# A change to a kernel

A Trainium2 kernel in raw Bass for eight cores. Each change is traced through the code before it is run; then its result is given, and at the end why.

## The inputs

From the reference program:

~~~python
D_MODEL = 2048
BATCH = 4
SEQ = 2048
DEPTH = 1
MEM_LEN = 256
HEAD_DIM = 128
NSA_HEADS = 8
NSA_KV_HEADS = 2
NSA_GROUP = NSA_HEADS // NSA_KV_HEADS
NSA_WIDTH = NSA_HEADS * HEAD_DIM
KV_WIDTH = NSA_KV_HEADS * HEAD_DIM
N_BRANCH = 3
CONV_WIDTH = D_MODEL - NSA_WIDTH
CONV_KERNEL = 31
CMP_LEN = 32
CMP_STRIDE = 16
SEL_BLK = 64
N_SEL = 16
WINDOW = 512
Q_BLOCK = 128
SEL_Q_CHUNK = 64
MEM_HEADS = 4
MEM_WIDTH = MEM_HEADS * HEAD_DIM
FFN_HIDDEN = -(-8 * D_MODEL // (3 * 256)) * 256
IN_SIZES = (NSA_WIDTH, KV_WIDTH, KV_WIDTH, KV_WIDTH, KV_WIDTH, KV_WIDTH, KV_WIDTH, N_BRANCH * NSA_HEADS, 2 * CONV_WIDTH)
IN_WIDTH = sum(IN_SIZES)
NEG_INF = -1e30
FORCE_BONUS = 1e3
kernel_name = 'hymba_nsa_conformer_hybrid_block'
def setup_inputs(seed: int = 0) -> dict:
    key = jax.random.key(seed)
    ks = jax.random.split(key, 40)
    f32 = jnp.float32
    def nrm(k, shape, scale):
        return jax.random.normal(k, shape, f32) * scale
    def gain(k, n):
        return 1.0 + 0.01 * jax.random.normal(k, (DEPTH, n), f32)
    L, dh = DEPTH, HEAD_DIM
    return {
        'x': nrm(ks[0], (BATCH, SEQ, D_MODEL), 1.0),
        'mem': nrm(ks[1], (BATCH, MEM_LEN, D_MODEL), 1.0),
        'norm_mix': gain(ks[2], D_MODEL),
        'w_in': nrm(ks[3], (L, D_MODEL, IN_WIDTH), D_MODEL ** -0.5),
        'gate_b': nrm(ks[4], (L, N_BRANCH * NSA_HEADS), 0.01),
        'q_norm': gain(ks[5], dh),
        'k_norm_cmp': gain(ks[6], dh),
        'k_norm_slc': gain(ks[7], dh),
        'k_norm_win': gain(ks[8], dh),
        'cmp_pos_k': nrm(ks[9], (L, CMP_LEN, dh), 0.1),
        'cmp_pos_v': nrm(ks[10], (L, CMP_LEN, dh), 0.1),
        'cmp_k_w1': nrm(ks[11], (L, CMP_LEN * dh, dh), (CMP_LEN * dh) ** -0.5),
        'cmp_k_w2': nrm(ks[12], (L, dh, dh), dh ** -0.5),
        'cmp_v_w1': nrm(ks[13], (L, CMP_LEN * dh, dh), (CMP_LEN * dh) ** -0.5),
        'cmp_v_w2': nrm(ks[14], (L, dh, dh), dh ** -0.5),
        'conv_w': nrm(ks[15], (L, CONV_KERNEL, CONV_WIDTH), CONV_KERNEL ** -0.5),
        'conv_b': nrm(ks[16], (L, CONV_WIDTH), 0.01),
        'conv_ln_g': gain(ks[17], CONV_WIDTH),
        'conv_ln_b': nrm(ks[18], (L, CONV_WIDTH), 0.01),
        'w_out': nrm(ks[19], (L, NSA_WIDTH + CONV_WIDTH, D_MODEL), (NSA_WIDTH + CONV_WIDTH) ** -0.5),
        'norm_mem_q': gain(ks[20], D_MODEL),
        'norm_mem_kv': gain(ks[21], D_MODEL),
        'w_mq': nrm(ks[22], (L, D_MODEL, MEM_WIDTH), D_MODEL ** -0.5),
        'w_mk': nrm(ks[23], (L, D_MODEL, MEM_WIDTH), D_MODEL ** -0.5),
        'w_mv': nrm(ks[24], (L, D_MODEL, MEM_WIDTH), D_MODEL ** -0.5),
        'mq_norm': gain(ks[25], dh),
        'mk_norm': gain(ks[26], dh),
        'w_mo': nrm(ks[27], (L, MEM_WIDTH, D_MODEL), MEM_WIDTH ** -0.5),
        'norm_ffn': gain(ks[28], D_MODEL),
        'w_gate': nrm(ks[29], (L, D_MODEL, FFN_HIDDEN), D_MODEL ** -0.5),
        'w_up': nrm(ks[30], (L, D_MODEL, FFN_HIDDEN), D_MODEL ** -0.5),
        'w_down': nrm(ks[31], (L, FFN_HIDDEN, D_MODEL), FFN_HIDDEN ** -0.5),
    }
~~~

## The kernel

This version passes the check below. Parts that the changes do not touch are left out, as marked.

~~~python
import numpy as np
import ml_dtypes
from contextlib import ExitStack
import concourse.bass as bass
import concourse.mybir as mybir
from concourse.bass_utils import run_bass_kernel_spmd
F32 = mybir.dt.float32
BF16 = mybir.dt.bfloat16
AF = mybir.ActivationFunctionType
ALU = mybir.AluOpType
NPBF = ml_dtypes.bfloat16
D = 2048
TQ = 1024
TC = 2048
NH = 8
# ... lines 16 to 22 left out
PV_NMIX, PV_NMQ, PV_NMKV, PV_NFFN = 0, 16, 32, 48
PV_QN, PV_KNC, PV_KNS, PV_KNW, PV_MQN, PV_MKN = 64, 65, 66, 67, 68, 69
PV_CB, PV_LNG, PV_LNB = 70, 78, 86
# ... lines 26 to 29 left out
NPV = PV_AB + 128
# ... lines 31 to 34 left out
NPH = 4
# ... lines 36 to 53 left out
WBLOCKS = _wblocks()
# ... lines 55 to 65 left out
def _add(d, tok):
    cur = d.get(tok.sem.id)
# ... lines 68 to 78 left out
class Eng:
# ... lines 80 to 91 left out
    def wait(self, tok):
# ... lines 93 to 96 left out
        if self.seen.get(tok.sem.id, 0) >= tok.val:
# ... lines 98 to 108 left out
class Scope:
# ... lines 110 to 112 left out
    def close(self):
        for off, n in self.blocks:
            self.K.arena_release(off, n)
        self.blocks = []
class Rot:
    def __init__(self, items):
        self.items = list(items)
        self.i = 0
    def next(self):
        it = self.items[self.i % len(self.items)]
        self.i += 1
        return it
class Kern:
# ... lines 126 to 130 left out
    def new_sem(self, name):
        self.nsem += 1
        return Sem(self.nc.alloc_semaphore(name=f"s{self.nsem}_{name}"))
    def buf(self, name):
        return Buf(name, self.fence)
    def free(self, bufs):
        for b in bufs:
            for t in b.w.values():
                _add(self.fence, t)
            for t in b.r.values():
                _add(self.fence, t)
# ... lines 142 to 156 left out
    def scope(self):
        return Scope(self)
    def tile(self, S, name, shape, dt, hi=False):
        esz = 4 if dt == F32 else 2
        nel = int(np.prod(shape[1:]))
        nb = (nel * esz + 63) // 64 * 64
        order = list(enumerate(self.afree))
        for i, (o, l) in (order[::-1] if hi else order):
            if l >= nb:
                if hi:
                    self.afree[i] = (o, l - nb)
                    o = o + l - nb
                else:
                    self.afree[i] = (o + nb, l - nb)
                if l == nb:
                    self.afree.pop(i)
                break
        else:
            raise RuntimeError(f"arena OOM allocating {name} {shape} ({nb}B); free={self.afree}")
        S.blocks.append((o, nb))
        self.apeak = max(self.apeak, o + nb)
        v = self.arena[:, o // 2:o // 2 + nel * esz // 2]
        if dt == F32:
            v = v.bitcast(F32)
        if len(shape) == 3:
            v = v.rearrange("p (a b) -> p a b", a=shape[1])
        elif len(shape) == 4:
            v = v.rearrange("p (a b c) -> p a b c", a=shape[1], b=shape[2])
        elif len(shape) == 5:
            v = v.rearrange("p (a b c d) -> p a b c d", a=shape[1], b=shape[2], c=shape[3])
        return v
    def _waits(self, E, r, w, pw):
# ... lines 189 to 215 left out
    def op(self, E, fn, r=(), w=(), pw=()):
        self._waits(E, r, w, pw)
        ins = fn()
        tok = E.issue(ins)
        self._upd(tok, r, w, pw)
        return tok
    def dma(self, Q, out, in_, r=(), w=(), pw=(), owner=None, **kw):
        self._waits(Q, r, w, pw)
        if owner is None:
            owner = (list(w) + list(pw) + list(r))[0]
        if owner.dsem is None:
            owner.dsem = self.new_sem("d" + owner.name)
        ins = Q.eng.dma_start(out=out, in_=in_, **kw)
        owner.dcnt += 16
        ins.then_inc(owner.dsem.h, 16)
        tok = Tok(owner.dsem, owner.dcnt, None)
        self._upd(tok, r, w, pw)
        return tok
    def mark(self, name):
        self.marks.append((name, self.PE.nins, self.ACT.nins, self.DVE.nins))
    def build(self):
# ... lines 237 to 246 left out
        self.xo = dr("xo", [D, TQ])
# ... lines 248 to 253 left out
        self.PE = Eng(self, nc.tensor, "pe", is_pe=True)
        self.ACT = Eng(self, nc.scalar, "act")
        self.DVE = Eng(self, nc.vector, "dve")
        self.POOL = Eng(self, nc.gpsimd, "pool")
        self.SP = Eng(self, nc.sync, "sp")
        PE, ACT, DVE, POOL, SP = self.PE, self.ACT, self.DVE, self.POOL, self.SP
        op, dma = self.op, self.dma
        self.arena_init()
        psum = es.enter_context(nc.psum_tensor("psum", [128, 4096], F32))
        self.bank = []
        self.bankb = []
# ... lines 265 to 268 left out
        bank, bankb = self.bank, self.bankb
        G = self.scope()
        pvec = self.tile(G, "pvec", [128, NPV], F32)
        pvb = self.buf("pvec")
        cid = self.tile(G, "cid", [128, 256], BF16)
        cidb = self.buf("cid")
        eps = self.tile(G, "eps", [128, 8], F32)
        epsb = self.buf("eps")
        dma(SP, pvec[:, :], self.pvec_d, w=[pvb])
        dma(SP, cid[:, :], self.cbf_d[:, CB_ID:CB_ID + 256], w=[cidb])
        op(DVE, lambda: nc.vector.memset(eps[:, 0:1], 1e-6), w=[epsb])
        op(DVE, lambda: nc.vector.memset(eps[:, 1:2], 1e-5), pw=[epsb])
        op(DVE, lambda: nc.vector.tensor_scalar(out=eps[:, 2:3], in0=pvec[:, PV_QN:PV_QN + 1], scalar1=DH ** -0.5, scalar2=None, op0=ALU.mult), r=[pvb], pw=[epsb])
        op(DVE, lambda: nc.vector.tensor_scalar(out=eps[:, 3:4], in0=pvec[:, PV_MQN:PV_MQN + 1], scalar1=DH ** -0.5, scalar2=None, op0=ALU.mult), r=[pvb], pw=[epsb])
        ident = cid[:, 0:128]
        ones = cid[:, 128:256]
        epsm = self.tile(G, "epsm", [128, 128], BF16)
        epsmb = self.buf("epsm")
        op(DVE, lambda: nc.vector.memset(epsm[:, :], 1e-6), w=[epsmb])
        op(DVE, lambda: nc.vector.memset(eps[:, 4:5], 1e-12), pw=[epsb])
        NSLOT = 6
        wslot = [self.tile(G, f"wslot{i}", [128, 4096], BF16) for i in range(NSLOT)]
        wslotb = [self.buf(f"wslot{i}") for i in range(NSLOT)]
# ... lines 292 to 304 stand in the diff
        self.wheld = []
        def wget():
            i = self.wcur
            self.wcur += 1
# ... lines 309 to 325 stand in the diff
        wg = self.tile(G, "wg", [128, 16, 24], BF16)
        wgb = self.buf("wg")
        w2 = self.tile(G, "w2", [128, 2, 128], BF16)
        w2b = self.buf("w2")
        kmnT = self.tile(G, "kmnT", [128, 4, 256], BF16)
        kmnTb = [self.buf(f"kmnT{h}") for h in range(4)]
        vm = self.tile(G, "vm", [128, 2, 512], BF16)
        vmb = self.buf("vm")
        rot_proj = Rot([0, 1, 2, 3])
        rot_ssq = Rot([4, 5])
        rot_tr = Rot([6, 7])
        self.flip = 0
        def evac_engine():
            self.flip ^= 1
            return ACT if self.flip else DVE
        def copy_op(E, out, in_, r, w=(), pw=()):
            if E is ACT:
                return op(ACT, lambda: nc.scalar.copy(out=out, in_=in_), r=r, w=w, pw=pw)
            return op(E, lambda: E.eng.tensor_copy(out=out, in_=in_), r=r, w=w, pw=pw)
        def sq_bufs(S, n):
            return [self.tile(S, f"sqx{j}", [128, 4, n], BF16) for j in range(2)], [self.buf(f"sqx{j}") for j in range(2)]
        def fm_sumsq(sqs, src, srcbufs, n, si, halves=1):
            sqx, sqxb = sqs
            def sq(k4):
                j = k4 % 2
                dst = sqx[j][:, :, 0:n]
                if halves > 1:
                    dst = dst.rearrange("p k (h t) -> p h k t", h=halves)
# ... lines 354 to 363 left out
        sqt = [self.tile(G, f"sqt{j}", [128, 512], BF16) for j in range(2)]
        sqtb = [self.buf(f"sqt{j}") for j in range(2)]
# ... lines 366 to 368 left out
        def pnorm(psi, n, gain_ap, gain_bufs, dst, dstb, extra=None):
# ... lines 370 to 401 left out
        A = self.scope()
        KnT = self.tile(A, "KnT", [128, 4, TC], BF16)
        KnTb = [[self.buf(f"KnT{i}_{c}") for c in range(4)] for i in range(4)]
        Vaug = self.tile(A, "Vaug", [128, 16, 4, NV], BF16)
        Vaugb = [self.buf(f"Vaug{i}") for i in range(16)]
# ... lines 407 to 470 left out
        n1.pop(0)()
        sched = {0: n1}
        n2, n3 = xnorm_steps(2), xnorm_steps(3)
        for i_, st in enumerate(n2):
            sched.setdefault(6 + i_, []).append(st)
# ... lines 476 to 480 left out
        for pair in ((0, 1), (2, 3)):
            for k_, (c0, kind) in enumerate(kvblocks):
                if pair[0] == 0:
                    kvw.append(wget())
                for c in pair:
                    kv_block(c, kind, k_, both=(k_ == 0))
                    for st in sched.get(sec, []):
                        st()
                    sec += 1
                if pair[0] == 2:
# ... lines 491 to 497 stand in the diff
        cbf = self.tile(A, "cbf", [128, CB_ID], BF16)
        cbb = self.buf("cbf")
        dma(SP, cbf[:, :], self.cbf_d[:, 0:CB_ID], w=[cbb])
        op(DVE, lambda: nc.vector.tensor_copy(out=Vaug[:, 0:2, :, 128:129].rearrange("p a b o -> p (a b) o"), in_=cbf[:, CB_REAL:CB_REAL + 1].unsqueeze(1).broadcast_to([128, 8, 1])), r=[cbb], w=Vaugb[0:2])
        MH = self.scope()
        hmT = self.tile(MH, "hmT", [128, 16, 256], BF16)
        hmTb = [self.buf(f"hmT{k}") for k in range(16)]
        rm = self.tile(MH, "rm", [128, 256], F32)
        rmb = self.buf("rm")
        sqm = sq_bufs(MH, 256)
        dma(POOL, hmT[:, :, :], self.memk.rearrange("p (k t) -> p k t", k=16), w=hmTb, owner=hmTb[0])
        own = lambda tc: (lambda kc: H[:, 1, 2 * tc:2 * tc + 2, kc, :])
        ownb = lambda tc: (lambda kc: [hTb[2 * tc][kc], hTb[2 * tc + 1][kc]])
        self.mark("q_proj")
        msi = rot_tr.next()
        msteps = fm_sumsq(sqm, lambda k4: hmT[:, k4 * 4:(k4 + 1) * 4, :], lambda k4: hmTb[k4 * 4:(k4 + 1) * 4], 256, msi)
        def mfin():
            fm_rstd(msi, 256, rm, rmb)
            for k in range(16):
                op(DVE, lambda: nc.vector.scalar_tensor_tensor(out=hmT[:, k, :], in0=hmT[:, k, :], scalar=pvec[:, PV_NMKV + k:PV_NMKV + k + 1], in1=rm[:, :], op0=ALU.mult, op1=ALU.mult), r=[rmb, pvb], w=[hmTb[k]])
# ... lines 518 to 567 left out
        kcmpb = self.buf("kcmpT")
        vcaug = self.tile(A, "vcaug", [128, 2, NVC], BF16)
        vcaugb = self.buf("vcaug")
# ... lines 571 to 582 left out
        def compress_steps(kind):
            st = {}
            def mm(g):
# ... lines 586 to 595 left out
                src = kcvcT[:, kind * 2 + g, :, :]
# ... lines 597 to 611 left out
        for j4 in range(4):
# ... lines 613 to 618 left out
            for cc in range(2):
                ch = j4 * 2 + cc
                for seg in range(3):
# ... lines 622 to 636 left out
                    op(DVE, lambda: nc.vector.tensor_tensor(out=hv, in0=ph(bank[pa][:, 0:n]), in1=sgv, op=ALU.mult), r=[bankb[pa], rttb[j]], pw=[hglub[ch]])
            for i_ in iab:
                wrel_i(i_)
        flush(0)
        P1.close()
        self.free([b for l in hTb for b in l] + [htailb, gtmpb])
        CK.close()
        self.free(kcvcb + [posbfb, posbb] + h1b)
        self.mark("attn")
        XS = self.scope()
        X = self.tile(XS, "X", [128, 8, 4, 288], BF16, hi=True)
        Xb = self.buf("X")
        for f in range(NPH):
            for s_ in range(4):
                dma(SP, X[f * 32:(f + 1) * 32, :, s_, :], hglu[s_ * 32:(s_ + 1) * 32, :, f, :, :].rearrange("p c s u -> p c (s u)"), r=hglub, pw=[Xb], owner=Xb)
        AT = self.scope()
        M = self.tile(AT, "selM", [128, 16, 512], BF16)
        Mb = self.buf("selM")
        bonus = self.tile(AT, "bonus", [128, 4, 32], F32)
# ... lines 656 to 667 stand in the diff
        oc0b = [self.buf(f"oc0_{j}") for j in range(2)]
        ocb = [self.tile(AT, f"ocb{j}", [128, 4, 128], BF16) for j in range(2)]
        ocbb = [self.buf(f"ocb{j}") for j in range(2)]
        rot_ocb = Rot([0, 1])
        rot_tmp = Rot([0, 1])
        imp = self.tile(AT, "imp", [128, 4, 32], F32)
        impb = self.buf("imp")
        sc2 = self.tile(AT, "sc2", [128, 4, 32], F32)
        sc2b = self.buf("sc2")
        m8 = self.tile(AT, "m8", [128, 16], F32)
        m8b = self.buf("m8")
        selbf = self.tile(AT, "selbf", [128, 4, 32], BF16)
        selbfb = self.buf("selbf")
        selT = self.tile(AT, "selT", [128, 512], BF16)
        selTb = self.buf("selT")
        scrb = [self.buf(f"scr{g}") for g in range(2)]
        rdt = [self.tile(AT, f"rd{j}", [128, 8], F32) for j in range(4)]
        rdb = [self.buf(f"rd{j}") for j in range(4)]
        rot_rd = Rot([0, 1, 2, 3])
# ... lines 687 to 708 left out
        def finish(b0, nv, h, tc, br, oc, ocbuf, mode, dst=None, dstb=None):
# ... lines 710 to 714 left out
            if br == 0:
                op(DVE, lambda: nc.vector.tensor_scalar(out=rv, in0=O[:, :, :, 128], scalar1=1e-30, scalar2=None, op0=ALU.max), r=ob, w=[rdb[rj]])
                op(DVE, lambda: nc.vector.reciprocal(out=rd[:, 0:4], in_=rd[:, 0:4]), w=[rdb[rj]])
            else:
                op(DVE, lambda: nc.vector.reciprocal(out=rv, in_=O[:, :, :, 128]), r=ob, w=[rdb[rj]])
            op(DVE, lambda: nc.vector.tensor_tensor(out=rd[:, 4:8], in0=rd[:, 0:4], in1=gates[:, tc * 4:tc * 4 + 4, h * 3 + br], op=ALU.mult), r=[gatesb], w=[rdb[rj]])
            f = rd[:, 4:8].rearrange("p (b j) -> p b j", b=2).unsqueeze(3).broadcast_to([128, 2, 2, 128])
            if mode == "first":
                op(DVE, lambda: nc.vector.tensor_tensor(out=oc[:, :, :].rearrange("p (b j) n -> p b j n", b=2), in0=O[:, :, :, 0:128], in1=f, op=ALU.mult), r=ob + [rdb[rj]], w=[ocbuf])
            else:
                tj = rot_tmp.next()
                op(DVE, lambda: nc.vector.tensor_tensor(out=rtt[tj][:, :].rearrange("p (b j n) -> p b j n", b=2, j=2), in0=O[:, :, :, 0:128], in1=f, op=ALU.mult), r=ob + [rdb[rj]], w=[rttb[tj]])
                ocf = oc[:, :, :].rearrange("p j n -> p (j n)")
                if mode == "add":
                    op(DVE, lambda: nc.vector.tensor_tensor(out=ocf, in0=ocf, in1=rtt[tj][:, :], op=ALU.add), r=[rttb[tj]], w=[ocbuf])
                else:
                    op(DVE, lambda: nc.vector.tensor_tensor(out=dst[:, :, :].rearrange("p j n -> p (j n)"), in0=ocf, in1=rtt[tj][:, :], op=ALU.add), r=[rttb[tj], ocbuf], w=[dstb])
# ... lines 732 to 747 stand in the diff
                    if jobs[done][3] and done == n - L:
                        break
                    jobs[done][1](pjs[done])
                    done += 1
                for it in list(later):
                    it[0] -= 1
                    if it[0] <= 0:
                        later.remove(it)
                        it[1]()
            assert done == len(jobs)
            while later:
                later.pop(0)[1]()
        jobs = []
        def cmp_job(g, h, tc, oc, ocbuf, post=None):
            nv = NVC if tc == 1 else NV
            st = {}
            def sc():
                st["b0"] = rot_O.next()
                si = rot_S.next()
                op(PE, lambda: nc.tensor.matmul(bank[si][:, :], lhsT=kcmpT[:, g, :], rhs=qnT[:, h, tc * 512:(tc + 1) * 512], start=True, stop=False), r=[kcmpb, qnTb[h][tc]], w=[bankb[si]])
# ... lines 768 to 772 left out
            def pvf(pj):
# ... lines 774 to 776 left out
                if tc == 1:
# ... lines 778 to 780 left out
                    src = acc_view(b0, nv)[:, :, :, 129:161]
# ... lines 782 to 790 left out
        def branch_jobs(g, h, tc, br, oc, ocbuf):
# ... lines 792 to 797 left out
            for n_, dl in enumerate(dls):
# ... lines 799 to 813 left out
                def mask(pj, dl=dl, j0=j0):
                    pvw = Pt[pj][:, j0 * 128:512]
                    if win:
                        if dl == 4:
                            op(DVE, lambda: nc.vector.tensor_tensor(out=pvw, in0=pvw, in1=WIN[:, j0 * 128:512], op=ALU.mult), r=[cbb], w=[Ptb[pj]])
                    elif tc == 0 or dl == 0:
                        pass
                    else:
                        md = mdiag(dl, j0)
                        if md is not None:
                            p4 = pvw.rearrange("p (b j n) -> p b j n", j=2, n=128) if j0 == 0 else pvw.rearrange("p (j n) -> p j n", n=128)
                            op(DVE, lambda: nc.vector.tensor_tensor(out=p4, in0=p4, in1=md, op=ALU.mult), r=[Mb], w=[Ptb[pj]])
                        else:
                            for j in range(j0, 4):
                                pw_ = Pt[pj][:, j * 128:(j + 1) * 128]
                                op(DVE, lambda: nc.vector.tensor_tensor(out=pw_, in0=pw_, in1=M[:, qts[j] - dl, j * 128:(j + 1) * 128], op=ALU.mult), r=[Mb], w=[Ptb[pj]])
                def pvf(pj, dl=dl, j0=j0, n_=n_, last=last):
                    b0 = st["b0"]
                    vs = (2 if win else 0) + g
                    pv(pj, j0, b0, lambda j: Vaug[:, qts[j] - dl, vs, :], lambda j: [Vaugb[qts[j] - dl]], NV, n_ == 0, last)
                    if last:
                        if win:
                            finish(b0, NV, h, tc, 2, oc, ocbuf, "add")
                        else:
# ... lines 838 to 844 stand in the diff
                                copy_op(evac_engine(), catA[:, h, tc * 512:(tc + 1) * 512].rearrange("p (f n) -> p f n", f=NPH), tv[:, 0:512].rearrange("p (n f) -> p f n", f=NPH), r=[bankb[tb2]], w=[catTb[h][tc]])
                            later.append([9, outT])
                jobs.append((sc, pvf, mask, n_ == 0))
        def topk(g):
            op(DVE, lambda: nc.vector.tensor_tensor(out=imp[:, :, :], in0=imp[:, :, :], in1=bonus[:, :, :], op=ALU.add), r=[bonusb], w=[impb])
            def one(j):
                op(DVE, lambda: nc.vector.max(out=m8[:, 0:8], in_=imp[:, j, :]), r=[impb], w=[m8b])
                op(DVE, lambda: nc.vector.match_replace(out=sc2[:, j, :], in_to_replace=m8[:, 0:8], in_values=imp[:, j, :], imm_value=-3.0e38), r=[impb, m8b], w=[sc2b])
                op(DVE, lambda: nc.vector.max(out=m8[:, 8:16], in_=sc2[:, j, :]), r=[sc2b], w=[m8b])
                op(DVE, lambda: nc.vector.tensor_scalar(out=selbf[:, j, :], in0=imp[:, j, :], scalar1=m8[:, 15:16], scalar2=None, op0=ALU.is_ge), r=[impb, m8b], w=[selbfb])
# ... lines 855 to 861 stand in the diff
                copy_op(DVE, selT[0:32, :], tbv[0:32, 0:512], r=[bankb[tb]], w=[selTb])
                dma(SP, self.selscr[g], selT[0:32, :], r=[selTb], w=[scrb[g]])
                for b_ in range(2):
                    row = self.selscr[g][b_:b_ + 1, :]
                    src = bass.AP(tensor=row.tensor, offset=row.offset, ap=[[0, 64], [1024, 16], [1, 512]])
                    dma(SP, M[b_ * 64:(b_ + 1) * 64, :, :], src, r=[scrb[g]], w=[Mb] if b_ == 0 else [], pw=[] if b_ == 0 else [Mb], owner=Mb)
            later.append([11, mbuild])
        for g in range(2):
            c1 = lambda hl: cmp_job(g, 4 * g + hl, 1, oc1[hl], oc1b[hl], post=(lambda g=g: topk(g)) if hl == 3 else None)
            c1(0)
            for hl in range(4):
                h = 4 * g + hl
                o_, ob_ = oc0[hl % 2], oc0b[hl % 2]
                cmp_job(g, h, 0, o_, ob_)
                branch_jobs(g, h, 0, 2, o_, ob_)
                c1(1 if hl == 0 else 3) if hl < 2 else None
                branch_jobs(g, h, 0, 1, o_, ob_)
                c1(2) if hl == 0 else None
            for hl in range(4):
                branch_jobs(g, 4 * g + hl, 1, 2, oc1[hl], oc1b[hl])
            for hl in range(4):
# ... lines 883 to 903 stand in the diff
        stat_bank = {(0, 0): 4, (0, 1): 5, (1, 0): 6, (1, 1): 7}
        mean = [self.tile(CV, f"mean{t}", [128, 512], F32) for t in range(2)]
        meanb = [self.buf(f"mean{t}") for t in range(2)]
        rstd = [self.tile(CV, f"rstd{t}", [128, 512], F32) for t in range(2)]
        rstdb = [self.buf(f"rstd{t}") for t in range(2)]
        t1 = [self.tile(CV, f"t1_{j}", [128, 512], F32) for j in range(2)]
        t1b = [self.buf(f"t1_{j}") for j in range(2)]
        def ln_prep(tc):
            sb0, sb1 = stat_bank[(tc, 0)], stat_bank[(tc, 1)]
            mn, rs, mb, rb_ = mean[tc], rstd[tc], meanb[tc], rstdb[tc]
            op(DVE, lambda: nc.vector.tensor_scalar(out=mn[:, :], in0=bank[sb0][:, :], scalar1=1.0 / 1024, scalar2=None, op0=ALU.mult), r=[bankb[sb0]], w=[mb])
            op(DVE, lambda: nc.vector.tensor_tensor(out=rs[:, :], in0=mn[:, :], in1=mn[:, :], op=ALU.mult), r=[mb], w=[rb_])
            op(DVE, lambda: nc.vector.scalar_tensor_tensor(out=rs[:, :], in0=bank[sb1][:, :], scalar=1.0 / 1024, in1=rs[:, :], op0=ALU.mult, op1=ALU.subtract), r=[bankb[sb1]], w=[rb_])
            op(ACT, lambda: nc.scalar.activation(out=rs[:, :], in_=rs[:, :], func=AF.Ln, bias=eps[:, 1:2]), r=[epsb], w=[rb_])
# ... lines 918 to 930 stand in the diff
            def mm():
                for kind in range(2):
# ... lines 933 to 979 stand in the diff
            return acc
# ... lines 981 to 1002 stand in the diff
        xsq = [self.tile(M, f"xsq{j}", [128, 512], BF16) for j in range(3)]
        xsqb = [self.buf(f"xsq{j}") for j in range(3)]
        rot_xsq = Rot([0, 1, 2])
        rot_o2 = Rot([0, 1, 2, 3, 4, 5])
        pend = []
        for j in range(4):
            wB, wBb = wget()
            iB = self.wheld[-1]
            for tc in range(2):
# ... lines 1012 to 1031 stand in the diff
        msx = [self.tile(M2, f"msx{t}", [128, 512], BF16) for t in range(2)]
        msxb = [self.buf(f"msx{t}") for t in range(2)]
        for tc in range(2):
            op(ACT, lambda: nc.scalar.activation(out=msx[tc][:, :], in_=bank[ms_bank[tc]][:, :], func=AF.Copy, scale=1.0 / D), r=[bankb[ms_bank[tc]]], w=[msxb[tc]])
        qmnT = self.tile(M2, "qmnT", [128, 4, TQ], BF16)
        qmnTb = [[self.buf(f"qmnT{h}_{t}") for t in range(2)] for h in range(4)]
        omT = self.tile(M2, "omT", [128, 4, TQ], BF16)
        omTb = [[self.buf(f"omT{h}_{t}") for t in range(2)] for h in range(4)]
        Pm = [self.tile(M2, f"Pm{j}", [128, 2, 512], BF16) for j in range(2)]
        Pmb = [[self.buf(f"Pm{j}_{m}") for m in range(2)] for j in range(2)]
        rlm = [self.tile(M2, f"rlm{j}", [128, 512], F32) for j in range(2)]
        rlmb = [self.buf(f"rlm{j}") for j in range(2)]
        h3T, h3Tb = h2T, h2Tb
        wmq = [wget(), wget()]
        wmo = [wget(), wget()]
        rot_pj = Rot([0, 1])
        rot_sc = Rot([2, 3])
        rot_mi = Rot([0, 1])
        def mq(h, tc):
            wt, wb = wmq[h // 2]
            psi = rot_pj.next()
            for kc in range(16):
                op(PE, lambda: nc.tensor.matmul(bank[psi][:, :], lhsT=wt[:, kc, (h % 2) * 128:(h % 2 + 1) * 128], rhs=h2T[tc][kc // 4][:, kc % 4, :], start=(kc == 0), stop=(kc == 15)), r=[wb, h2Tb[tc][kc]], w=[bankb[psi]])
            pnorm(psi, 512, eps[:, 3:4], [epsb], qmnT[:, h, tc * 512:(tc + 1) * 512], qmnTb[h][tc], extra=(msx[tc][:, :], msxb[tc]))
        def ma_s(h, tc):
            j = rot_mi.next()
            for mt in range(2):
                si = rot_sc.next()
                op(PE, lambda: nc.tensor.matmul(bank[si][:, :], lhsT=kmnT[:, h, mt * 128:(mt + 1) * 128], rhs=qmnT[:, h, tc * 512:(tc + 1) * 512], start=True, stop=True), r=[kmnTb[h], qmnTb[h][tc]], w=[bankb[si]])
                op(ACT, lambda: nc.scalar.activation(out=Pm[j][:, mt, :], in_=bank[si][:, :], func=AF.Exp), r=[bankb[si]], w=[Pmb[j][mt]])
            return j
        def ma_o(h, tc, j):
            ob, lb = 6, 7
            for mt in range(2):
                op(PE, lambda: nc.tensor.matmul(bank[lb][:, :], lhsT=ones, rhs=Pm[j][:, mt, :], start=(mt == 0), stop=(mt == 1)), r=[Pmb[j][mt], cidb], w=[bankb[lb]])
            for mt in range(2):
                op(PE, lambda: nc.tensor.matmul(bank[ob][:, :], lhsT=vm[:, mt, h * 128:(h + 1) * 128], rhs=Pm[j][:, mt, :], start=(mt == 0), stop=(mt == 1)), r=[Pmb[j][mt], vmb], w=[bankb[ob]])
            op(ACT, lambda: nc.scalar.activation(out=rlm[j][:, :], in_=bank[lb][:, :], func=AF.Ln), r=[bankb[lb]], w=[rlmb[j]])
            op(ACT, lambda: nc.scalar.activation(out=rlm[j][:, :], in_=rlm[j][:, :], func=AF.Exp, scale=-1.0), w=[rlmb[j]])
            op(DVE, lambda: nc.vector.tensor_tensor(out=omT[:, h, tc * 512:(tc + 1) * 512], in0=bank[ob][:, :], in1=rlm[j][:, :], op=ALU.mult), r=[bankb[ob], rlmb[j]], w=[omTb[h][tc]])
        rot_mo = Rot([0, 1, 2, 3])
        r3 = [self.tile(M3, f"r3_{t}", [128, 512], F32) for t in range(2)]
# ... lines 1074 to 1080 stand in the diff
            st_ = {}
            for n in range(6):
                if n < 4:
                    mq(n, tc)
                if n >= 2:
                    ma_o(n - 2, tc, st_[n - 2])
                flush(0)
                if 1 <= n <= 4:
                    st_[n - 1] = ma_s(n - 1, tc)
                for _ in range(4):
                    if h3:
                        h3.pop(0)()
            if tc == 1:
                wrel(2)
            pend = []
            for d in range(16):
                psi = rot_mo.next()
# ... lines 1098 to 1122 left out
        for jb in range(22):
# ... lines 1124 to 1126 left out
            for tc in range(2):
                for cc in range(2):
# ... lines 1129 to 1134 left out
                    if jb == 0 and tc == 0:
                        for _ in range(8):
                            h3.pop(0)()
                    sj = rot_sgt.next()
                    op(ACT, lambda: nc.scalar.activation(out=sgt[sj][:, :], in_=bank[pg][:, :], func=AF.Silu), r=[bankb[pg]], w=[sgtb[sj]])
                    op(DVE, lambda: nc.vector.tensor_tensor(out=actT[aj][:, cc, tc * 512:(tc + 1) * 512], in0=bank[pu][:, :], in1=sgt[sj][:, :], op=ALU.mult), r=[bankb[pu], sgtb[sj]], w=[actTb[aj][cc][tc]])
            wrel(2, newest=True)
            wdt, wdb = wget()
            dheld.append((aj, wdt, wdb))
            if jb % 2 == 0:
                continue
            for d in range(16):
                for tc in range(2):
                    psi = rot_mo.next()
                    n_ = 0
                    for (a_, wd_, wdb_) in dheld:
                        for cc in range(2):
                            op(PE, lambda: nc.tensor.matmul(bank[psi][:, :], lhsT=wd_[:, cc, d * 128:(d + 1) * 128], rhs=actT[a_][:, cc, tc * 512:(tc + 1) * 512], start=(n_ == 0), stop=(n_ == 3)), r=[wdb_, actTb[a_][cc][tc]], w=[bankb[psi]])
                            n_ += 1
# ... lines 1154 to 1160 stand in the diff
        self.mark("out")
        for sem, val in self.outtoks:
            SP.eng.wait_ge(sem.h, val)
        return nc
def _bf(a):
    return np.ascontiguousarray(a.astype(np.float32)).astype(NPBF)
def _own_pos():
    n = np.arange(TQ)
    return 512 * (n // 256) + 256 + n % 256
def _consts(s):
    first_real = 0 if s == 1 else 256
    slopes = 2.0 ** (-(np.arange(NH) + 1.0))
# ... lines 1173 to 1231 left out
def _conv_taps(I):
    cw = np.asarray(I["conv_w"], np.float32)[0].reshape(31, 8, 4, 32)
# ... lines 1234 to 1300 left out
~~~

## The check

Each version is built for the chip and then run in the instruction-level simulator with its race detector on. The run must end, and the outputs must be finite and agree with the reference within bounds. A version can fail by a data race, a semaphore race, a deadlock, NaN or inf, wrong values, a read of memory that it has not written, or a refusal by the build. The simulator fills memory that was never written with NaN and refuses most reads of bytes that still belong to an earlier tile.

## Change 1, to the kernel above

~~~diff
--- before.py
+++ after.py
@@ -292,13 +292,20 @@
         self.wq = []
         self.wnext_issue = 0
         self.wreleased = set()
+        self.wfree = list(range(NSLOT))
+        self.wslot_of = {}
+        self.lent = (4, 5)
+        conv0 = [b[0][0] for b in WBLOCKS].index("conv")
         def wissue(upto=10 ** 9):
             while self.wnext_issue < min(upto, len(self.wq)):
                 i = self.wnext_issue
-                if i >= NSLOT and (i - NSLOT) not in self.wreleased:
+                ok = [s for s in self.wfree if i < conv0 or s not in self.lent]
+                if not ok:
                     break
                 n_ = self.wq[i][0] * self.wq[i][1]
-                s_ = i % NSLOT
+                s_ = ok[0]
+                self.wfree.remove(s_)
+                self.wslot_of[i] = s_
                 dma(POOL, wslot[s_][:, 0:n_], self.wall[i, :, 0:n_], w=[wslotb[s_]])
                 self.wnext_issue += 1
         self.wcur = 0
@@ -309,17 +316,20 @@
             wissue()
             assert i < self.wnext_issue, "weight block not issuable: too many blocks held"
             self.wheld.append(i)
-            s_ = i % NSLOT
+            s_ = self.wslot_of[i]
             shp = self.wq[i]
             return wslot[s_][:, 0:shp[0] * shp[1]].rearrange("p (k n) -> p k n", k=shp[0]), wslotb[s_]
         def wrel_i(i):
             self.wheld.remove(i)
             self.wreleased.add(i)
+            self.wfree.append(self.wslot_of[i])
             wissue()
         def wrel(n=None, newest=False):
             n = len(self.wheld) if n is None else n
             for _ in range(n):
-                self.wreleased.add(self.wheld.pop(-1 if newest else 0))
+                i = self.wheld.pop(-1 if newest else 0)
+                self.wreleased.add(i)
+                self.wfree.append(self.wslot_of[i])
             wissue()
         kvblocks = [(C_KC, "kc"), (C_VC, "vc"), (C_KSL, "ksl"), (C_KW, "kw"), (C_VSL, "vsl"), (C_VW, "vw")]
         self.wq = [shp for _, shp in WBLOCKS]
@@ -491,7 +501,8 @@
                     wrel(1)
         S0.close()
         self.free(sq0[1] + rxb + [b for l in hTb for b in l])
-        qnT = self.tile(A, "qnT", [128, NH, TQ], BF16)
+        CT = self.scope()
+        qnT = self.tile(CT, "qnT", [128, NH, TQ], BF16)
         qnTb = [[self.buf(f"qnT{h}_{c}") for c in range(2)] for h in range(NH)]
         gates = self.tile(A, "gates", [128, 8, 24], F32)
         gatesb = self.buf("gates")
@@ -656,12 +667,11 @@
         bonusb = self.buf("bonus")
         dma(SP, bonus[:, :, :], self.bonus_d.rearrange("p (i n) -> p i n", i=4), w=[bonusb])
         NP_ = 8
-        Pt = [self.tile(AT, f"Pt{j}", [128, 512], BF16) for j in range(NP_)]
-        Ptb = [self.buf(f"Pt{j}") for j in range(NP_)]
+        Pt = [self.tile(AT, f"Pt{j}", [128, 512], BF16) for j in range(NP_ - 2)] + sqt
+        Ptb = [self.buf(f"Pt{j}") for j in range(NP_ - 2)] + sqtb
         rot_P = Rot(range(NP_))
         rot_S = Rot([0, 1, 6])
         rot_O = Rot([2, 4])
-        rot_T = Rot([7])
         oc1 = [self.tile(AT, f"oc1_{j}", [128, 4, 128], F32) for j in range(4)]
         oc1b = [self.buf(f"oc1_{j}") for j in range(4)]
         oc0 = [self.tile(AT, f"oc0_{j}", [128, 4, 128], F32) for j in range(2)]
@@ -732,16 +742,72 @@
             return rj
         HG.close()
         self.free(hglub)
-        CT = self.scope()
-        catA = self.tile(CT, "catA", [128, 8, TQ], BF16, hi=True)
-        catTb = [[self.buf(f"catT{c}_{t}") for t in range(2)] for c in range(16)]
+        catA = qnT
+        catTb = qnTb + [[self.buf(f"catT{c}_{t}") for t in range(2)] for c in range(8)]
+        assert all(i in self.wfree for i in self.lent)
+        self.free([wslotb[i] for i in self.lent])
+        CV = self.scope()
+        cvp_ = [wslot[i][:, :].bitcast(F32).rearrange("p (c t) -> p c t", c=2) for i in self.lent]
+        cvp_ += [self.tile(CV, f"cv{j}", [128, 2, TQ], F32) for j in range(2)]
+        cvx = lambda ch, tc: cvp_[ch // 2][:, ch % 2, tc * 512:(tc + 1) * 512]
+        cvb_ = [[self.buf(f"cv{c}_{t}") for t in range(2)] for c in range(8)]
+        stg = [self.tile(AT, f"stg{j}", [128, 512], F32) for j in range(2)]
+        stgb = [self.buf(f"stg{j}") for j in range(2)]
+        xres = [[None, None] for _ in range(16)]
+        xrb = [[None, None] for _ in range(16)]
+        xorder = [(4 * j + dd, tc) for j in range(4) for tc in range(2) for dd in range(4)]
+        def xres_load(d, tc):
+            xres[d][tc] = self.tile(G, f"xres{d}_{tc}", [128, 512], F32, hi=True)
+            xrb[d][tc] = self.buf(f"xres{d}_{tc}")
+            dma(SP, xres[d][tc], self.xo[d * 128:(d + 1) * 128, tc * 512:(tc + 1) * 512], w=[xrb[d][tc]])
+        cst = {}
+        def conv_mm(n, m0, m1):
+            cp, s_ = n // 4, n % 4
+            for q in range(m0, m1):
+                b2, m = q // 9, q % 9
+                bi = 2 * n + b2
+                if bi % 3 == 0 and m == 0:
+                    if cst:
+                        wrel_i(cst["i"])
+                    cst["w"] = wget()
+                    cst["i"] = self.wheld[-1]
+                cw, cwb = cst["w"]
+                Xv = X[:, 2 * cp + b2, s_, :].rearrange("p (s u) -> p s u", s=4)
+                op(PE, lambda: nc.tensor.matmul(bank[7][:, b2 * 256:(b2 + 1) * 256], lhsT=cw[:, bi % 3, m * 128:(m + 1) * 128], rhs=Xv[:, :, m:m + 64], start=(m == 0 and b2 == 0), stop=(m == 8), skip_group_check=True), r=[cwb, Xb], w=[bankb[7]])
+        def conv_evac(n):
+            cp, s_ = n // 4, n % 4
+            j = n % 2
+            copy_op(evac_engine(), stg[j][:, :], bank[7][:, :], r=[bankb[7]], w=[stgb[j]])
+            for f in range(NPH):
+                dst = cvp_[cp][s_ * 32:(s_ + 1) * 32, :, :].rearrange("p c (t f n) -> p c t f n", t=2, f=NPH)[:, :, :, f, :]
+                src = stg[j][f * 32:(f + 1) * 32, :].rearrange("p (c t n) -> p c t n", c=2, t=2)
+                dma(SP, dst, src, r=[stgb[j]], pw=[b for c in range(2) for b in cvb_[2 * cp + c]], owner=stgb[j])
+        def conv_end():
+            wrel_i(cst["i"])
+            XS.close()
+            self.free([Xb])
+            for d, tc in xorder[0:9]:
+                xres_load(d, tc)
+        fill = []
+        for n in range(16):
+            for q in range(0, 18, 3):
+                fill.append(lambda n=n, q=q: conv_mm(n, q, q + 3))
+            fill.append(lambda n=n: conv_evac(n))
+            fill.append(lambda: None)
+        fill.append(conv_end)
         later = []
         def run_jobs(jobs, L=5, D=3):
             pjs = []
             done = 0
+            F0, F1 = 36, len(jobs) - 16
+            nf = len(fill)
+            emitted = 0
             for n in range(len(jobs) + L + 2):
                 if n < len(jobs):
                     pjs.append(jobs[n][0]())
+                while fill and n >= F0 and emitted < nf * (n - F0 + 1) / (F1 - F0):
+                    fill.pop(0)()
+                    emitted += 1
                 if 0 <= n - D < len(jobs) and jobs[n - D][2] is not None:
                     jobs[n - D][2](pjs[n - D])
                 while done < len(jobs) and done <= n - L:
@@ -838,7 +904,7 @@
                             cj = rot_ocb.next()
                             finish(b0, NV, h, tc, 1, oc, ocbuf, "last", ocb[cj], ocbb[cj])
                             def outT():
-                                tb2 = rot_T.next()
+                                tb2 = rot_S.next()
                                 tv = bank[tb2].bitcast(BF16)
                                 for j in range(4):
                                     op(PE, lambda: nc.tensor.transpose(out=tv[:, j * 128:(j + 1) * 128], in_=ocb[cj][:, j, :], identity=ident), r=[ocbb[cj], cidb], w=[bankb[tb2]])
@@ -855,7 +921,7 @@
             for j in range(4):
                 later.append([1 + 2 * j, lambda j=j: one(j)])
             def mbuild():
-                tb = rot_T.next()
+                tb = rot_S.next()
                 tbv = bank[tb].bitcast(BF16)
                 for j in range(4):
                     op(PE, lambda: nc.tensor.transpose(out=tbv[0:32, j * 128:(j + 1) * 128], in_=selbf[:, j, :], identity=ident), r=[selbfb, cidb], w=[bankb[tb]])
@@ -883,21 +949,13 @@
                 branch_jobs(g, 4 * g + hl, 1, 1, oc1[hl], oc1b[hl])
         run_jobs(jobs)
         AT.close()
-        self.free([bonusb, impb, sc2b, m8b, selbfb, selTb, Mb] + Ptb + oc1b + oc0b + ocbb + rdb)
+        self.free([bonusb, impb, sc2b, m8b, selbfb, selTb, Mb] + Ptb[0:NP_ - 2] + oc1b + oc0b + ocbb + rdb + stgb)
         A.close()
-        self.free([b for l in KnTb for b in l] + Vaugb + [b for l in qnTb for b in l] + [gatesb, kcmpb, vcaugb, cbb])
-        self.mark("conv")
-        CV = self.scope()
-        xres = [None, None]
-        xrb = [[None, None] for _ in range(16)]
-        def xres_load(tc):
-            xres[tc] = self.tile(G, f"xres{tc}", [128, 16, 512], F32, hi=(tc == 0))
-            for d in range(16):
-                xrb[d][tc] = self.buf(f"xres{d}_{tc}")
-                dma(SP, xres[tc][:, d, :], self.xo[d * 128:(d + 1) * 128, tc * 512:(tc + 1) * 512], w=[xrb[d][tc]])
-        xres_load(0)
-        cv = self.tile(CV, "cv", [128, 8, TQ], F32)
-        cvb_ = [[self.buf(f"cv{c}_{t}") for t in range(2)] for c in range(8)]
+        self.free([b for l in KnTb for b in l] + Vaugb + [gatesb, kcmpb, vcaugb, cbb])
+        self.mark("w_out")
+        for d, tc in xorder[9:]:
+            xres_load(d, tc)
+        catB = self.tile(CT, "catB", [128, 8, TQ], BF16)
         cvs = [self.tile(CV, f"cvs{j}", [128, 2, 512], BF16) for j in range(2)]
         cvsb = [self.buf(f"cvs{j}") for j in range(2)]
         rot_cvs = Rot([0, 1])
@@ -918,13 +976,12 @@
             op(ACT, lambda: nc.scalar.activation(out=rs[:, :], in_=rs[:, :], func=AF.Exp, scale=-0.5), w=[rb_])
         def ln_chunk(tc, ch):
             j = ch % 2
-            op(DVE, lambda: nc.vector.scalar_tensor_tensor(out=t1[j][:, :], in0=cv[:, ch, tc * 512:(tc + 1) * 512], scalar=pvec[:, PV_CB + ch:PV_CB + ch + 1], in1=mean[tc][:, :], op0=ALU.add, op1=ALU.subtract), r=[cvb_[ch][tc], meanb[tc], pvb], w=[t1b[j]])
+            op(DVE, lambda: nc.vector.scalar_tensor_tensor(out=t1[j][:, :], in0=cvx(ch, tc), scalar=pvec[:, PV_CB + ch:PV_CB + ch + 1], in1=mean[tc][:, :], op0=ALU.add, op1=ALU.subtract), r=[cvb_[ch][tc], meanb[tc], pvb], w=[t1b[j]])
             op(DVE, lambda: nc.vector.tensor_tensor(out=t1[j][:, :], in0=t1[j][:, :], in1=rstd[tc][:, :], op=ALU.mult), r=[rstdb[tc]], w=[t1b[j]])
             op(ACT, lambda: nc.scalar.activation(out=catB[:, ch, tc * 512:(tc + 1) * 512], in_=t1[j][:, :], func=AF.Silu, scale=pvec[:, PV_LNG + ch:PV_LNG + ch + 1], bias=pvec[:, PV_LNB + ch:PV_LNB + ch + 1]), r=[t1b[j], pvb], w=[catTb[8 + ch][tc]])
-        cvp = []
         def cv_stats(ch, tc):
             sj = rot_cvs.next()
-            src = cv[:, ch, tc * 512:(tc + 1) * 512]
+            src = cvx(ch, tc)
             cb1 = pvec[:, PV_CB + ch:PV_CB + ch + 1]
             op(DVE, lambda: nc.vector.tensor_scalar(out=cvs[sj][:, 0, :], in0=src, scalar1=cb1, scalar2=None, op0=ALU.add), r=[cvb_[ch][tc], pvb], w=[cvsb[sj]])
             op(ACT, lambda: nc.scalar.activation(out=cvs[sj][:, 1, :], in_=src, func=AF.Square, bias=cb1), r=[cvb_[ch][tc], pvb], pw=[cvsb[sj]])
@@ -933,47 +990,13 @@
                     sb_ = stat_bank[(tc, kind)]
                     op(PE, lambda: nc.tensor.matmul(bank[sb_][:, :], lhsT=ones, rhs=cvs[sj][:, kind, :], start=(ch == 0), stop=(ch == 7)), r=[cvsb[sj], cidb], w=[bankb[sb_]])
             return mm
-        pend = []
-        cw = None
-        for n in range(16):
-            cp, s_ = n // 4, n % 4
-            psi = rot_proj.next()
-            for b2 in range(2):
-                bi = 2 * n + b2
-                if bi % 3 == 0:
-                    if cw is not None:
-                        wrel(1)
-                    cw, cwb = wget()
-                Xv = X[:, 2 * cp + b2, s_, :].rearrange("p (s u) -> p s u", s=4)
-                for m in range(9):
-                    op(PE, lambda: nc.tensor.matmul(bank[psi][:, b2 * 256:(b2 + 1) * 256], lhsT=cw[:, bi % 3, m * 128:(m + 1) * 128], rhs=Xv[:, :, m:m + 64], start=(m == 0 and b2 == 0), stop=(m == 8), skip_group_check=True), r=[cwb, Xb], w=[bankb[psi]])
-            while len(pend) > 0:
-                pend.pop(0)()
-            if cvp:
-                pend.append(cv_stats(*cvp.pop(0)))
-            for f in range(NPH):
-                dstv = cv[s_ * 32:(s_ + 1) * 32, 2 * cp:2 * cp + 2, :].rearrange("p c (t f n) -> p c t f n", t=2, f=NPH)[:, :, :, f, :]
-                srcv = bank[psi][f * 32:(f + 1) * 32, :].rearrange("p (c t n) -> p c t n", c=2, t=2)
-                copy_op(ACT if n % 2 else DVE, dstv, srcv, r=[bankb[psi]], pw=cvb_[2 * cp] + cvb_[2 * cp + 1])
-            if s_ == 3:
-                cvp += [(2 * cp + c, t) for c in range(2) for t in range(2)]
-        while cvp or pend:
-            while pend:
-                pend.pop(0)()
-            if cvp:
-                pend.append(cv_stats(*cvp.pop(0)))
-        wrel(1)
-        XS.close()
-        self.free([Xb])
-        catB = self.tile(CT, "catB", [128, 8, TQ], BF16)
-        self.mark("w_out")
         ms_bank = [6, 7]
         def add_res(psi, d, tc):
-            dst = xres[tc][:, d, :]
+            dst = xres[d][tc][:, :]
             op(DVE, lambda: nc.vector.tensor_tensor(out=dst, in0=bank[psi][:, :], in1=dst, op=ALU.add), r=[bankb[psi]], w=[xrb[d][tc]])
         def sq_res(d, tc):
             j = rot_xsq.next()
-            src = xres[tc][:, d, :]
+            src = xres[d][tc][:, :]
             op(ACT, lambda: nc.scalar.activation(out=xsq[j][:, :], in_=src, func=AF.Square), r=[xrb[d][tc]], w=[xsqb[j]])
             def acc():
                 op(PE, lambda: nc.tensor.matmul(bank[ms_bank[tc]][:, :], lhsT=ones, rhs=xsq[j][:, :], start=(d == 0), stop=(d == 15)), r=[xsqb[j], cidb], w=[bankb[ms_bank[tc]]])
@@ -981,22 +1004,38 @@
         def wo(psi, wt, wb, cat, c0, dd, tc, start, stop):
             for kc in range(8):
                 op(PE, lambda: nc.tensor.matmul(bank[psi][:, :], lhsT=wt[:, kc, dd * 128:(dd + 1) * 128], rhs=cat[:, kc, tc * 512:(tc + 1) * 512], start=(start and kc == 0), stop=(stop and kc == 7)), r=[wb, catTb[c0 + kc][tc]], w=[bankb[psi]])
-        ln_prep(0)
-        ln_prep(1)
-        lnq = [(tc, ch) for tc in range(2) for ch in range(8)]
-        wA = []
-        wAi = []
-        for j in range(4):
-            wA.append(wget())
-            wAi.append(self.wheld[-1])
-            for dd in range(4):
-                psi = rot_proj.next()
-                wo(psi, wA[j][0], wA[j][1], catA, 0, dd, 0, True, True)
-                ln_chunk(*lnq.pop(0))
-                add_res(psi, 4 * j + dd, 0)
+        chains = [(j, tc, dd) for j in range(4) for tc in range(2) for dd in range(4)]
+        stats = [(ch, tc) for tc in range(2) for ch in range(8)]
+        post = {}
+        for ch in range(8):
+            post.setdefault(10 + ch, []).append(lambda ch=ch: ln_chunk(0, ch))
+            post.setdefault(19 + ch, []).append(lambda ch=ch: ln_chunk(1, ch))
+        post.setdefault(9, []).append(lambda: ln_prep(0))
+        post.setdefault(18, []).append(lambda: ln_prep(1))
+        pend = []
+        wA = None
+        for i, (j, tc, dd) in enumerate(chains):
+            if tc == 0 and dd == 0:
+                if wA is not None:
+                    wrel_i(iA)
+                wA = wget()
+                iA = self.wheld[-1]
+            psi = rot_proj.next()
+            wo(psi, wA[0], wA[1], catA, 0, dd, tc, True, True)
+            while pend:
+                pend.pop(0)()
+            if stats:
+                pend.append(cv_stats(*stats.pop(0)))
+            for fn in post.get(i, []):
+                fn()
+            add_res(psi, 4 * j + dd, tc)
+        wrel_i(iA)
         CV.close()
-        self.free([b for l in cvb_ for b in l] + cvsb + meanb + rstdb + t1b)
-        xres_load(1)
+        self.free([b for l in cvb_ for b in l] + cvsb + meanb + rstdb + t1b + [b for l in qnTb for b in l])
+        for i in self.lent:
+            wslotb[i] = self.buf(f"wslot{i}r")
+        self.lent = ()
+        wissue()
         M = self.scope()
         h2T = [[self.tile(M, f"h2T{t}_{i}", [128, 4, 512], BF16) for i in range(4)] for t in range(2)]
         h2Tb = [[self.buf(f"h2T{k}_{t}") for k in range(16)] for t in range(2)]
@@ -1012,20 +1051,17 @@
                 for dd in range(4):
                     d = 4 * j + dd
                     psi = rot_o2.next()
-                    if tc == 1:
-                        wo(psi, wA[j][0], wA[j][1], catA, 0, dd, tc, True, False)
-                    wo(psi, wB, wBb, catB, 8, dd, tc, tc == 0, True)
+                    wo(psi, wB, wBb, catB, 8, dd, tc, True, True)
                     while len(pend) > 1:
                         pend.pop(0)()
                     add_res(psi, d, tc)
                     pend.append(sq_res(d, tc))
-                    op(ACT, lambda: nc.scalar.activation(out=h2T[tc][d // 4][:, d % 4, :], in_=xres[tc][:, d, :], func=AF.Copy, scale=pvec[:, PV_NMQ + d:PV_NMQ + d + 1]), r=[xrb[d][tc], pvb], w=[h2Tb[tc][d]])
-            wrel_i(wAi[j])
+                    op(ACT, lambda: nc.scalar.activation(out=h2T[tc][d // 4][:, d % 4, :], in_=xres[d][tc][:, :], func=AF.Copy, scale=pvec[:, PV_NMQ + d:PV_NMQ + d + 1]), r=[xrb[d][tc], pvb], w=[h2Tb[tc][d]])
             wrel_i(iB)
         while pend:
             pend.pop(0)()
         CT.close()
-        self.free([b for l in catTb for b in l])
+        self.free([b for l in catTb[8:] for b in l])
         self.mark("mem")
         M2 = self.scope()
         M3 = self.scope()
@@ -1074,7 +1110,7 @@
         r3b = [self.buf(f"r3_{t}") for t in range(2)]
         def h3_steps(tc):
             def one(k):
-                op(DVE, lambda: nc.vector.scalar_tensor_tensor(out=h3T[tc][k // 4][:, k % 4, :], in0=xres[tc][:, k, :], scalar=pvec[:, PV_NFFN + k:PV_NFFN + k + 1], in1=r3[tc][:, :], op0=ALU.mult, op1=ALU.mult), r=[xrb[k][tc], r3b[tc], pvb], w=[h3Tb[tc][k]])
+                op(DVE, lambda: nc.vector.scalar_tensor_tensor(out=h3T[tc][k // 4][:, k % 4, :], in0=xres[k][tc][:, :], scalar=pvec[:, PV_NFFN + k:PV_NFFN + k + 1], in1=r3[tc][:, :], op0=ALU.mult, op1=ALU.mult), r=[xrb[k][tc], r3b[tc], pvb], w=[h3Tb[tc][k]])
             return [lambda k=k: one(k) for k in range(16)]
         h3 = []
         for tc in range(2):
@@ -1154,7 +1190,7 @@
                     add_res(psi, d, tc)
                     if jb == 21:
                         ob_ = self.buf(f"out{d}_{tc}")
-                        dma(SP, self.y[d * 128:(d + 1) * 128, tc * 512:(tc + 1) * 512], xres[tc][:, d, :], r=[xrb[d][tc]], owner=ob_)
+                        dma(SP, self.y[d * 128:(d + 1) * 128, tc * 512:(tc + 1) * 512], xres[d][tc][:, :], r=[xrb[d][tc]], owner=ob_)
                         self.outtoks.append((ob_.dsem, ob_.dcnt))
             dheld = []
             wrel()
~~~

### Trace

1. Hunks, in order.
 - Weight ring: `i % NSLOT` becomes the list `wfree`, with map `wslot_of`, `lent = (4, 5)` and `conv0`; `wrel` and `wrel_i` append to the list.
 - qnT moves from scope A to CT.
 - Pt keeps six tiles and takes `sqt` as the last two; `rot_T` (bank 7) goes.
 - catA becomes qnT; cv lives in slots 4, 5 and two 8 KiB tiles; stg, per-(d, tc) xres and the conv `fill` list on bank 7 are added, and `run_jobs` emits them.
 - outT and mbuild take `rot_S` banks 0, 1, 6.
 - After attention the old conv loop goes; catB is allocated there, and xres loads 9 to 31 are issued.
 - ln_chunk and cv_stats read `cvx`; add_res and sq_res index `xres[d][tc]`.
 - w_out runs as 32 A chains, then B chains, each added to xres; the lent slots return between them.
 - h2T, h3 and the final store use the new xres.

2. Weight ring, first trips: blocks 0 to 5 take slots 0 to 5. A later block takes `ok[0]`, a slot appended by a release; its DMA carries `w=[wslotb[s_]]`, so it waits for the PE reads. For `i >= conv0` only slots 0 to 3 qualify. Could POOL block a needed load? The slot's readers were emitted before the release, and blocks are issued in index order, so every wait points backwards. The layout of WBLOCKS is left out. `assert all(i in self.wfree for i in self.lent)` needs every pre-conv block released; the last visible release is `for i_ in iab: wrel_i(i_)`, and the rest are not printed.

3. Does the conv ring run dry? Blocks change at bi = 0, 3, ..., 30, eleven blocks of at most 3·1152 = 3456 elements, below 4096. `conv_mm` releases the old block before `wget`, so one is held out of four slots. `conv_end` releases the eleventh. A chains hold one at a time, in the order A0 to A3 then B0 to B3, which is the old consumption order.

4. Lent memory. A slot is 4096 bf16 = 8192 bytes, and `bitcast(F32)` gives 2·1024 floats. Who orders the first cv write after the last weight read? `self.free([wslotb[i] ...])` puts the slot tokens into the fence before `cvb_` is built by `self.buf`. On return, `self.free([b for l in cvb_ ...])` precedes `wslotb[i] = self.buf(...)`, and only then do `self.lent = ()` and `wissue()` run. `wget` returns `wslotb[s_]` from the same mutated list. Both directions are ordered.

5. The Pt change. The last two buffers are `sqtb` themselves, not new ones, so an exp into Pt[6] waits for pnorm's last access and mq's later pnorm waits for attention. They are left out of the free, as they belong to G. This closes.

6. catA over qnT. Could a score matmul read qnT[h][tc] after outT overwrote it? For tc = 0 the order is cmp, window, selected; for tc = 1 it is c1, window, selected. outT is appended only under `last` of branch 1, nine steps later, when every score for that (h, tc) has been emitted. `catTb = qnTb + ...` makes the write `w=[catTb[h][tc]]` wait for those PE reads. A chains read `catTb[c0 + kc]` with c0 = 0, hence qnTb; B uses 8 + kc. qnT sits in CT, so `A.close()` does not release it.

7. Bank 7. Trip n = 0 has 18 matmuls; only m = 0, b2 = 0 has start. The PSUM page of the Trainium skill says first_mm clears the whole bank in the written quadrants, so columns 256 to 511 find clear bits at b2 = 1, m = 0, overwrite, then accumulate. Other PE work between them goes to banks 0 to 6. The evacuation has `r=[bankb[7]]`, and the next conv_mm `w=[bankb[7]]`. Does anything else touch bank 7? The two printed users of `rot_T` now use `rot_S`, and outT and mbuild copy out at once under `bankb[tb]`. Unprinted attention lines cannot be checked for another use.

8. conv_evac layout. Bank columns are c·256 + t·128 + n. Destination `(t f n)` of 1024 gives n = 128; source `(c t n)` of 512 gives n = 128. Shapes are [32, 2, 2, 128] on both sides, with the partition in dim 0. The removed copies used the same mapping, f·32 to s_·32. All 64 pieces are disjoint, and SP moves F32 to F32, with no cast.

9. Four DMAs share the stg semaphore, and the DMA page of the Trainium skill warns about two in flight on one semaphore. Trip n = 0 reaches 64 on stg0; n = 2 first copies with `w=[stgb[0]]`, so it waits for 64, all four DMAs, before 80 to 128 can begin. A reader of channel 0 waits for 128, and n = 4 adds nothing until 128 was met. On the last trips, 14 and 15, both reach 512. No wait sits inside a group of four, because readers take the last count per semaphore. An early pass cannot occur.

10. Fill pacing: nf = 16·8 + 1 = 129. At n = F1 − 1 the bound is 129, so the list empties before attention ends, given F1 > F0; the job count is partly hidden. `conv_end` closes X, frees Xb, then creates nine xres buffers, which therefore wait for the conv reads. X takes 8·4·288·2 = 18432 bytes, and nine tiles take 9·2048 = 18432. SP waiting here waits on PE work emitted earlier, so no cycle appears.

11. Space in attention: catA (16384) and two Pt (2048) go; two cv tiles (16384) and two stg (4096) come, a net 2048 bytes. The arena limit and left-out tiles prevent a total. After `CV.close()` later phases hold the same 64 KiB of xres, in 2 KiB pieces.

12. catB is placed after `A.close()`, but `catTb[8:]` was built before attention. If the fence is a snapshot, can ACT write catB over live data? ln_chunk(0, 0) runs at chain 10 behind ln_prep(0), which needs stats matmuls for all eight channels. These follow all attention PE work, need DVE and ACT results issued after attention, and the cv DMAs out of stg. M's loads were consumed by DVE masks. The former occupants are therefore finished transitively.

13. w_out timing. Stats 0 to 7 are popped at chains 0 to 7, and their matmuls are emitted at 1 to 8; ln_prep(0) is at 9. Stats 8 to 15 end at 16; ln_prep(1) is at 18. Chunks occupy 10 to 17 and 19 to 26, so catB is complete before B. cvs has two slots: stat k needs matmul k − 2, emitted at chain k − 1. Stats banks 4 to 7 are read by ln_prep before ms_bank 6, 7 start.

14. Values: xres = x + A + B, each chain start and stop True, so no partial sum is lost. sq_res runs only after the B add, with d ascending per tc, so its start and stop stand. `xorder` equals the chain order, and every add waits on its own xrb load.

15. Weighing: nothing printed fails. The riskiest new access is cv written into lent weight slots while weights stream; the `self.free` ahead of `cvb_`, and the later one ahead of `wslot{i}r`, close it. What remains is the build: arena fragmentation, the lent assert, and hidden WBLOCKS keys. The forecast is a pass, with a build refusal the likeliest alternative.

Verdict before the run: it passes the check (chance of passing: 77 in 100).

### Result

The version passed the check. It also gave the right result on a Trainium2 chip.

## Why change 1 passed

A near version failed with a semaphore race:

~~~text
SemaphoreRace: Activation (I-5181) waits for semaphore $137 s38_dcv0_0 >= 64, which can be met by SP (I-4727) (incremented it to 16), SP (I-4728) (incremented it to 32), SP (I-4729) (incremented it to 48), SP (I-4730) (incremented it to 64) and also by SP (I-4949) (incremented it to 80), SP (I-4950) (incremented it to 96), SP (I-4951) (incremented it to 112), SP (I-4952) (incremented it to 128): on hardware the wait may pass after either.
~~~

From that version to this one:

~~~diff
--- before.py
+++ after.py
@@ -782,5 +782,5 @@
                 dst = cvp_[cp][s_ * 32:(s_ + 1) * 32, :, :].rearrange("p c (t f n) -> p c t f n", t=2, f=NPH)[:, :, :, f, :]
                 src = stg[j][f * 32:(f + 1) * 32, :].rearrange("p (c t n) -> p c t n", c=2, t=2)
-                dma(SP, dst, src, r=[stgb[j]], pw=[b for c in range(2) for b in cvb_[2 * cp + c]], owner=cvb_[2 * cp][0])
+                dma(SP, dst, src, r=[stgb[j]], pw=[b for c in range(2) for b in cvb_[2 * cp + c]], owner=stgb[j])
         def conv_end():
             wrel_i(cst["i"])
~~~

The place where the near version broke was the wait before a staging tile is reused. In `conv_evac`, groups from `stg[0]` and `stg[1]` can be in flight together, four DMAs and 64 counts per group.

The near version used `owner=cvb_[2 * cp][0]`, so all four `s_` trips of one `cp` counted on one semaphore. Its message shows `s38_dcv0_0 >= 64` reachable by I-4727 to I-4730 and also by I-4949 to I-4952. By their counts these are the groups of n = 0 and n = 1, and Activation I-5181 is likely the n = 2 copy that rewrites `stg[0]`. Nothing orders the second group after that wait or after the first group's increments, so it could pass while `stg[0]` is still being read.

With `owner=stgb[j]`, the n = 0 and n = 1 groups count on separate semaphores. The next group on the same semaphore, n = 2, follows the copy declared `w=[stgb[j]]`, which waited for 64.

The deciding rule comes from the message. The Trainium skill's DMA page supports it: one semaphore per in-flight slot. That the near version corrupts data on a chip is not run.

The trace in hindsight. Step 2 overstated one condition: the assert over `self.lent` needs only slots 4 and 5 to be in `wfree`, so a pre-conv block still held in another slot would not trip it. Step 9 decided it: it counted 64 per group, 128 after n = 2, and 512 on each staging semaphore at n = 14 and 15, and these recount correctly. Its claim about which count readers take rests on `_upd` and `_waits`, which are left out.

Steps 2 (held blocks, `WBLOCKS`), 5 (`pnorm`), 7 (other uses of bank 7), 10 (job count), 11 (arena total) and 12 (how the fence is taken) also rested on left-out lines. The pass settles the doubts about the lent-slot assert, the arena space and the build. The forecast's riskiest access was the lent slots; the near version shows that the staging semaphore was as delicate.

To carry over. When a change adds DMAs out of rotating staging tiles, check which semaphore each group counts on: a wait for one group's count must not be reachable by another group that is ordered neither after that wait nor after the increments it counts.
